# A change to a kernel

A Trainium2 kernel in Tile for eight cores. Each change is traced through the code before it is run; then its result is given, and at the end why.

## The inputs

From the reference program:

~~~python
D_MODEL = 2048
BATCH = 1
SEQ = 256
DEPTH = 2
N_MIXERS = 2
N_S5 = (DEPTH + 1) // 2
N_CONV = DEPTH // 2
S5_GROUP = 16
S5_GROUPS = D_MODEL // S5_GROUP
S5_STATE = 64
S5_CHUNK = 128
DT_MIN = 1e-3
DT_MAX = 1e-1
CONV_WIDTH = 31
D_FF = ((8 * D_MODEL + 3 * 256 - 1) // (3 * 256)) * 256
ALPHA = (2 * DEPTH) ** 0.25
BETA = (8 * DEPTH) ** -0.25
LN_EPS = 1e-5
N_MOD = 6
kernel_name = 'hybrid_s5_conformer_conv_deepnorm_adaln'
_drawn_inputs = setup_float32
def setup_float32(seed: int = 0) -> dict:
    key = jax.random.key(0)
    ks = jax.random.split(key, 24)
    f32 = jnp.float32
    D, G, P, I, F, W = D_MODEL, S5_GROUPS, S5_STATE, S5_GROUP, D_FF, CONV_WIDTH
    nrm = lambda k, shape, s: jax.random.normal(k, shape, f32) * s
    n_idx = jnp.arange(P, dtype=f32)
    return {
        'x': nrm(ks[0], (BATCH, SEQ, D), 1.0),
        'c': nrm(ks[1], (BATCH, D), 1.0),
        'ada_w': nrm(ks[2], (DEPTH, D, N_MOD * D), 0.1 * D ** -0.5),
        'ada_b': nrm(ks[3], (DEPTH, N_MOD * D), 0.01),
        'ln_g': 1.0 + nrm(ks[4], (DEPTH, 2, D), 0.01),
        'ln_b': nrm(ks[5], (DEPTH, 2, D), 0.01),
        's5_lam_re': -0.5 + nrm(ks[6], (N_S5, G, P), 0.01),
        's5_lam_im': math.pi * n_idx + nrm(ks[7], (N_S5, G, P), 0.01),
        's5_log_dt': jax.random.uniform(ks[8], (N_S5, G), f32, math.log(DT_MIN), math.log(DT_MAX)),
        's5_b_re': nrm(ks[9], (N_S5, G, P, I), (2 * I) ** -0.5),
        's5_b_im': nrm(ks[10], (N_S5, G, P, I), (2 * I) ** -0.5),
        's5_c_re': nrm(ks[11], (N_S5, G, I, P), (2 * P) ** -0.5),
        's5_c_im': nrm(ks[12], (N_S5, G, I, P), (2 * P) ** -0.5),
        's5_d': nrm(ks[13], (N_S5, D), 1.0),
        's5_w_glu': nrm(ks[14], (N_S5, D, 2 * D), BETA * D ** -0.5),
        'cv_w_pw1': nrm(ks[15], (N_CONV, D, 2 * D), D ** -0.5),
        'cv_w_dw': nrm(ks[16], (N_CONV, W, D), W ** -0.5),
        'cv_b_dw': nrm(ks[17], (N_CONV, D), 0.01),
        'cv_norm_g': 1.0 + nrm(ks[18], (N_CONV, D), 0.01),
        'cv_norm_b': nrm(ks[19], (N_CONV, D), 0.01),
        'cv_w_pw2': nrm(ks[20], (N_CONV, D, D), BETA * D ** -0.5),
        'ffn_w_gu': nrm(ks[21], (DEPTH, D, 2 * F), D ** -0.5),
        'ffn_w_down': nrm(ks[22], (DEPTH, F, D), BETA * F ** -0.5),
    }
def setup_float32(seed=0):
    import zlib
    import numpy as np
    out = dict(_drawn_inputs(seed))
    spreads = {}
    factors = {'ada_b': 6.92,
     'ln_g': 2.769,
     'ln_b': 2.701,
     's5_lam_re': 64.0,
     's5_lam_im': 64.0,
     's5_log_dt': 64.0,
     's5_b_re': 64.0,
     's5_b_im': 64.0,
     's5_c_re': 64.0,
     's5_c_im': 64.0,
     'cv_b_dw': 8.0,
     'cv_norm_g': 64.0,
     'cv_norm_b': 64.0}
    for name, (base, spread) in spreads.items():
        noise = np.random.default_rng([zlib.crc32(name.encode()), seed]).standard_normal(out[name].shape)
        drawn = base * np.exp(spread * noise) if base else spread * noise
        out[name] = __import__('jax').numpy.asarray(drawn.astype(out[name].dtype))
    for name, factor in factors.items():
        out[name] = (out[name] * factor).astype(out[name].dtype)
    return out
def setup_inputs():
    return {k: jnp.asarray(v).astype(jnp.bfloat16) for k, v in setup_float32(0).items()}
~~~

## The kernel

This version passes the check below. Parts that the changes do not touch are left out, as marked.

~~~python
import math
from concourse import bass, mybir
BF = mybir.dt.bfloat16
F32 = mybir.dt.float32
I32 = mybir.dt.int32
I16 = mybir.dt.int16
ALU = mybir.AluOpType
ACTF = mybir.ActivationFunctionType
AX = mybir.AxisListType
GROUPS = [list(range(8))]
CORES = ("core_a", "core_b", "hbm")
D = 2048
SEQ = 256
FF = 5632
FL = FF // 8
W = 31
ALPHA = 4 ** 0.25
EPS = 1e-5
T8 = 8
NC_ = 32
def input_shard_spec():
    return {
# ... lines 23 to 37 left out
    }
def kernel(tc, ins, outs):
    from contextlib import ExitStack
    with ExitStack() as es:
        es.enter_context(tc.manual_schedule(engines={mybir.EngineType.PE, mybir.EngineType.Pool, mybir.EngineType.DVE, mybir.EngineType.Activation}))
        _kernel(tc, ins, outs, es)
def _kernel(tc, ins, outs, es):
    nc = tc.nc
    V, S, G, PE, SP = nc.vector, nc.scalar, nc.gpsimd, nc.tensor, nc.sync
# ... lines 47 to 49 left out
    wpool = es.enter_context(tc.sbuf_pool(name="wts", bufs=1))
    psum = es.enter_context(tc.psum_pool(name="ps", bufs=1))
    def ct(shape, dt, name):
        return cpool.tile(shape, dt, name=name, tag=name)
    def st(shape, dt, tag, bufs=2):
        return spool.tile(shape, dt, name=tag, tag=tag, bufs=bufs)
    def mmps(shape=(128, 512), dt=F32):
        return psum.tile(list(shape), dt, name="mm", tag="mm", bufs=6)
    def auxps(shape=(128, 512), dt=F32):
        return psum.tile(list(shape), dt, name="aux", tag="aux", bufs=2)
    crow = ct([16, 128], BF, "crow")
    SP.dma_start(out=crow[:], in_=ins["c"][0].rearrange("(k p) -> k p", p=128))
    braw = ct([128, 2, 8, 16], BF, "braw")
    pid = SP.partition_id()
    identf = ct([128, 128], F32, "identf")
    G.memset(identf[:], 0.0)
    G.affine_select(out=identf[:], in_=identf[:], compare_op=ALU.not_equal, fill=1.0, base=0, pattern=[[-1, 128]], channel_multiplier=1)
    ident = ct([128, 128], BF, "ident")
    vrow = ct([128, 128], BF, "vrow")
    V.memset(vrow[:], 0.0)
    V.tensor_copy(ident[:], identf[:])
    NK = 41
    kvi = ct([128, NK], F32, "kvi")
    G.iota(kvi[:, 0:9], [[1, 9]], base=0, channel_multiplier=0, allow_small_or_imprecise_dtypes=True)
    G.iota(kvi[:, 9:41], [[8, 32]], base=0, channel_multiplier=0, allow_small_or_imprecise_dtypes=True)
    onesf = ct([128, 128], F32, "onesf")
    V.memset(onesf[:], 1.0)
    invd = ct([128, 1], F32, "invd")
    V.memset(invd[:], 1.0 / D)
    mhalf = ct([128, 1], F32, "mhalf")
    V.memset(mhalf[:], -0.5)
    ZC = st([128, 2, 2, 8, 8, 2, 16], BF, "big16", 1)
    Zp, CW = ZC[:, 0], ZC[:, 1]
    Cp = ct([128, 2, 8, 2, 16], BF, "Cp")
    V.memset(Cp[:], 0.0)
# ... lines 85 to 87 left out
    AHEAD = 700 * 1024
    gate = [None]
    def wload(out, in_):
        d = SP.dma_start(out=out, in_=in_)
        size = 2 * math.prod(out.shape)
        ahead = 0
        if gate[0] is not None:
            tc.add_manual_dep(d.ins, gate[0].ins.name, sync_dep, reason="exchange first")
            gate[0] = None
        for prev, n in reversed(hist):
            if ahead >= AHEAD:
                tc.add_manual_dep(d.ins, prev.ins.name, sync_dep, reason="dma queue depth")
                break
            ahead += n
        hist.append((d, size))
        return d
    dtrow = ct([8, 2], BF, "dtrow")
    S.dma_start(out=dtrow[:], in_=ins["s5_log_dt"][0].rearrange("(a e) -> a e", e=2))
    lamrow = ct([8, 2, 128], BF, "lamrow")
    S.dma_start(out=lamrow[:, 0, :], in_=ins["s5_lam_re"][0].rearrange("(a e) p -> a (e p)", e=2))
    S.dma_start(out=lamrow[:, 1, :], in_=ins["s5_lam_im"][0].rearrange("(a e) p -> a (e p)", e=2))
    craw = ct([128, 2, 2, 2, 64], BF, "craw")
    for ri, nm in enumerate(("s5_c_re", "s5_c_im")):
# ... lines 111 to 114 left out
    OFF = {}
    o = 24
    for nm, n in (("s5_d", 2), ("ln_g", 8), ("ln_b", 8), ("cv_b_dw", 2), ("cv_w_dw", 62), ("cv_norm_g", 2), ("cv_norm_b", 2)):
        OFF[nm] = o
        o += n
    def load_vrow():
        own = bass.ds(pid * 256, 256)
        SP.dma_start(out=vrow[0:24, :], in_=ins["ada_b"].rearrange("l (m n) -> (l m) n", m=6)[:, own].rearrange("a (j n) -> a j n", n=128))
        G.dma_start(out=vrow[24:26, :], in_=ins["s5_d"].rearrange("l (j n) -> (l j) n", n=128))
        for nm in ("ln_g", "ln_b"):
            SP.dma_start(out=vrow[OFF[nm] : OFF[nm] + 8, :], in_=ins[nm].rearrange("l t n -> (l t) n")[:, own].rearrange("a (j n) -> a j n", n=128))
        G.dma_start(out=vrow[OFF["cv_b_dw"] : OFF["cv_b_dw"] + 2, :], in_=ins["cv_b_dw"].rearrange("l (j n) -> (l j) n", n=128))
        G.dma_start(out=vrow[OFF["cv_w_dw"] : OFF["cv_w_dw"] + 62, :], in_=ins["cv_w_dw"].rearrange("l t (j n) -> (l t j) n", n=128))
    def slot():
        return wpool.tile([128, 3072], BF, name="w", tag="w", bufs=12)
    def mslot():
        return wpool.tile([128, 2048], BF, name="m", tag="m", bufs=MSLOTS)
    MSLOTS = 9
    def load_mat(src):
        ts = []
        src = src.rearrange("(k p) n -> p k n", p=128)
        for q in range(2):
            t = mslot()[:].rearrange("p (k n) -> p k n", k=8)
            for e in range(2):
                wload(t[:, 4 * e : 4 * e + 4], src[:, 8 * q + 4 * e : 8 * q + 4 * e + 4, :])
            ts.append(t)
        return lambda k, c: ts[k // 8][:, k % 8, 128 * c : 128 * c + 128]
    def load_ada(l, m):
        return load_mat(ins["ada_w"][l, :, bass.ds(pid * 256 + m * 2048, 256)])
    def load_cols(w, off):
        return load_mat(w[:, bass.ds(pid * 256 + off, 256)])
    def load_gu(l):
        ts = [slot()[:, 0:2816].rearrange("p (k n) -> p k n", k=2) for _ in range(8)]
        for parts in (((0, 0, 384), (1, 0, 448)), ((0, 384, 704), (1, 448, 704))):
            for q, t in enumerate(ts):
                for gv, a, b in parts:
                    src = ins["ffn_w_gu"][l, 256 * q : 256 * q + 256, bass.ds(pid * FL + gv * FF + a, b - a)]
                    wload(t[:, :, gv * FL + a : gv * FL + b], src.rearrange("(k p) n -> p k n", p=128))
        return ts
    def load_down(l):
        ts = []
        for q in range(4):
            t = slot()
            w = ins["ffn_w_down"][l, :, 512 * q : 512 * q + 512]
            for a, b in ((0, 3), (3, 5)):
                wload(t[:, 512 * a : 512 * b].rearrange("p (k n) -> p k n", k=b - a), w[64 + 128 * a : 64 + 128 * b].rearrange("(k p) n -> p k n", p=128))
            G.memset(t[0:64, 2560:3072], 0.0)
            wload(t[64:128, 2560:3072], w[0:64, :])
            ts.append(t)
        return ts
    SP.dma_start(out=braw[:, 0], in_=ins["s5_b_re"][0].rearrange("(a e) p i -> (e p) a i", e=2))
    SP.dma_start(out=braw[:, 1], in_=ins["s5_b_im"][0].rearrange("(a e) p i -> (e p) a i", e=2))
    w_sc = load_ada(0, 1)
    load_vrow()
    for nm in ("cv_norm_g", "cv_norm_b"):
# ... lines 170 to 189 left out
    V.tensor_tensor(out=lrt[:], in0=lam[:], in1=dt[:].unsqueeze(1).broadcast_to([128, 2, 8]), op=ALU.mult)
    bK = [128, NK, 8]
    tA, tB_, tC = (slot()[:].bitcast(F32) for _ in range(3))
    v3 = lambda t, i: t[:, 328 * i : 328 * i + 328].rearrange("p (k a) -> p k a", a=8)
    angr, Emag, ang, nr = (v3(tA, i) for i in range(4))
    sn, cs = v3(tB_, 0), v3(tB_, 1)
    MAGIC = 12582912.0
    CW1 = 6.28125
    CW2 = 2 * math.pi - CW1
    PI_ = 3.1415925
# ... lines 200 to 203 left out
        V.tensor_tensor(out=ang[:, k], in0=lrt[:, 1, :].unsqueeze(1).broadcast_to(sh_), in1=kb, op=ALU.mult)
        yield
        V.tensor_scalar(out=nr[:, k], in0=ang[:, k], scalar1=1.0 / (2 * math.pi), scalar2=MAGIC, op0=ALU.mult, op1=ALU.add)
        yield
        V.tensor_scalar(out=nr[:, k], in0=nr[:, k], scalar1=MAGIC, scalar2=None, op0=ALU.subtract)
        yield
        V.scalar_tensor_tensor(out=ang[:, k], in0=nr[:, k], scalar=-CW1, in1=ang[:, k], op0=ALU.mult, op1=ALU.add)
        yield
        V.scalar_tensor_tensor(out=ang[:, k], in0=nr[:, k], scalar=-CW2, in1=ang[:, k], op0=ALU.mult, op1=ALU.add)
        yield
        V.tensor_scalar(out=ang[:, k], in0=ang[:, k], scalar1=PI_, scalar2=-PI_, op0=ALU.min, op1=ALU.max)
    def tables_b(a, b):
        k = slice(a, b)
        S.activation(cs[:, k], ang[:, k], ACTF.Sin, scale=0.5)
        S.activation(sn[:, k], ang[:, k], ACTF.Sin)
        S.activation(cs[:, k], cs[:, k], ACTF.Square)
        V.tensor_scalar(out=cs[:, k], in0=cs[:, k], scalar1=-2.0, scalar2=1.0, op0=ALU.mult, op1=ALU.add)
    V.tensor_tensor(out=angr, in0=lrt[:, 0, :].unsqueeze(1).broadcast_to(bK), in1=kvi[:].unsqueeze(2).broadcast_to(bK), op=ALU.mult)
# ... lines 222 to 225 left out
    V.tensor_tensor(out=den[:], in0=lam[:], in1=lam[:], op=ALU.mult)
    next(ta)
    rden = ct([128, 8], F32, "rden")
    V.tensor_tensor(out=rden[:], in0=den[:, 0], in1=den[:, 1], op=ALU.add)
# ... lines 230 to 233 left out
    V.tensor_tensor(out=rl[:], in0=lam[:], in1=rden[:].unsqueeze(1).broadcast_to([128, 2, 8]), op=ALU.mult)
    next(ta)
    ch = ct([128, 16], F32, "ch")
    V.tensor_scalar(out=ch[:], in0=psc[:, 0:16], scalar1=0.5, scalar2=None, op0=ALU.mult)
    next(ta, None)
    cact = ct([128, 16], BF, "cact")
    V.scalar_tensor_tensor(out=cact[:], in0=cth[:], scalar=1.0, in1=ch[:], op0=ALU.add, op1=ALU.mult)
    tables_b(0, 9)
    pw = ct([128, 2, 9, 8], F32, "pw")
    V.tensor_tensor(out=pw[:, 1], in0=Emag[:, 0:9, :], in1=sn[:, 0:9, :], op=ALU.mult)
    V.tensor_tensor(out=pw[:, 0], in0=Emag[:, 0:9, :], in1=cs[:, 0:9, :], op=ALU.mult)
    pwx = st([128, 2, 9, 8, 16], BF, "gz1", 1)
    G.tensor_copy(pwx[:, 1], pw[:, 1].unsqueeze(3).broadcast_to([128, 9, 8, 16]))
    Mbd = st([128, 2, 8, 128], BF, "gz0", 1)
    G.memset(Mbd[:], 0.0)
    G.memset(CW[:, 0], 0.0)
    for ri in range(2):
        S.copy(craw[:, ri, :, 1, :], craw[:, ri, :, 0, :])
    S.copy(pwx[:, 0], pw[:, 0].unsqueeze(3).broadcast_to([128, 9, 8, 16]))
    ai1 = pw[:, 1, 1, :]
    am1 = ct([128, 8], F32, "am1")
    cf = ct([128, 2, 8], F32, "cf")
    tcf = ct([128, 2, 8], F32, "tcf")
    V.tensor_tensor(out=tcf[:, 0], in0=ai1, in1=rl[:, 1], op=ALU.mult)
    V.tensor_scalar(out=am1[:], in0=pw[:, 0, 1, :], scalar1=1.0, scalar2=None, op0=ALU.subtract)
    V.tensor_tensor(out=cf[:, 1], in0=ai1, in1=rl[:, 0], op=ALU.mult)
    V.tensor_tensor(out=cf[:, 0], in0=am1[:], in1=rl[:, 0], op=ALU.mult)
    V.tensor_tensor(out=tcf[:, 1], in0=am1[:], in1=rl[:, 1], op=ALU.mult)
    V.tensor_tensor(out=cf[:, 0], in0=cf[:, 0], in1=tcf[:, 0], op=ALU.add)
    V.tensor_tensor(out=cf[:, 1], in0=cf[:, 1], in1=tcf[:, 1], op=ALU.subtract)
    sB = [128, 8, 16]
    Bb = ct([128, 2, 8, 16], BF, "Bb")
    tB = [ct(sB, F32, f"tB{i}") for i in range(4)]
    cr_ = cf[:, 0].unsqueeze(2).broadcast_to(sB)
    ci_ = cf[:, 1].unsqueeze(2).broadcast_to(sB)
    V.tensor_tensor(out=tB[0][:], in0=braw[:, 0], in1=cr_, op=ALU.mult)
    V.tensor_tensor(out=tB[2][:], in0=braw[:, 1], in1=cr_, op=ALU.mult)
    V.tensor_tensor(out=tB[1][:], in0=braw[:, 1], in1=ci_, op=ALU.mult)
    V.tensor_tensor(out=tB[3][:], in0=braw[:, 0], in1=ci_, op=ALU.mult)
    V.tensor_tensor(out=Bb[:, 0], in0=tB[0][:], in1=tB[1][:], op=ALU.subtract)
    V.tensor_tensor(out=Bb[:, 1], in0=tB[2][:], in1=tB[3][:], op=ALU.add)
    def cmul(dst, pk, x, E, ri, two, h=None):
        aa = slice(0, 8) if h is None else slice(4 * h, 4 * h + 4)
        sZ = [128, 8, aa.stop - aa.start, 16]
        pbc = lambda q: pwx[:, q, pk : pk + 8, aa]
        xbc = lambda q: x[:, q, aa].unsqueeze(1).broadcast_to(sZ)
        E.tensor_tensor(out=two[:, 0, :, aa], in0=pbc(0), in1=xbc(ri), op=ALU.mult)
        E.tensor_tensor(out=two[:, 1, :, aa], in0=pbc(1), in1=xbc(1 - ri), op=ALU.mult)
        for e in range(2):
            pp = slice(64 * e, 64 * e + 64)
            f = lambda t: t.rearrange("p k a i -> p (k a) i") if h is None else t
            E.tensor_tensor(out=f(dst[pp, ri, :, aa, e]), in0=f(two[pp, 0, :, aa]), in1=f(two[pp, 1, :, aa]), op=ALU.subtract if ri == 0 else ALU.add)
    Cc = ct([128, 2, 8, 16], BF, "Cc")
    ps = auxps((128, 2, 2, 128), BF)
    for ri in range(2):
        for h in range(2):
            PE.transpose(ps[:, ri, h, :], craw[:, ri, h].rearrange("p d q -> p (d q)"), ident[:])
    for ri in range(2):
        for e in range(2):
            pp = slice(64 * e, 64 * e + 64)
            src = ps[pp, ri].rearrange("p h (a e o) -> p (h a) e o", a=4, e=2)[:, :, e, :]
            S.copy(Cc[pp, ri], src)
            S.mul(Cp[pp, ri, :, e], src, 1.0 - 2.0 * ri)
    ps = auxps()
    PE.matmul(ps[:, 0:128], lhsT=vrow[:], rhs=ident[:], start=True, stop=True)
    vec = ct([128, 128], F32, "vec")
    S.copy(vec[:], ps[:, 0:128])
    def vcol(nm, idx=0):
        return vec[:, OFF[nm] + 2 * idx : OFF[nm] + 2 * idx + 2]
    mods = [ct([128, 6, 2], F32, f"mod{l}") for l in range(2)]
    def gemv_mm(w):
        ps = auxps()
        for j in range(2):
            for k in range(16):
                PE.matmul(ps[:, j : j + 1], lhsT=w(k, j), rhs=cact[:, k : k + 1], start=(k == 0), stop=(k == 15))
        return ps
    def gemv_add(l, m, ps):
        V.tensor_tensor(out=mods[l][:, m, :], in0=ps[:, 0:2], in1=vec[:, 12 * l + 2 * m : 12 * l + 2 * m + 2], op=ALU.add)
        return mods[l][:, m, :]
    def gemv(l, m, w):
        return gemv_add(l, m, gemv_mm(w))
    def plus1(t, name, scale=1.0):
        r = ct([128, 2], F32, name)
        V.tensor_scalar(out=r[:], in0=t, scalar1=1.0, scalar2=scale, op0=ALU.add, op1=ALU.mult)
        return r
    def gb(l, which, sc1, sh, name):
        g = ct([128, 2], F32, name + "g")
        b = ct([128, 2], F32, name + "b")
        V.tensor_tensor(out=g[:], in0=vcol("ln_g", 2 * l + which), in1=sc1[:], op=ALU.mult)
        V.tensor_tensor(out=b[:], in0=vcol("ln_b", 2 * l + which), in1=sc1[:], op=ALU.mult)
        V.tensor_tensor(out=b[:], in0=b[:], in1=sh, op=ALU.add)
        return g, b
    env = {}
    H = 128
    FM = 264
    class Exchange:
        def __init__(self, tiles):
            self.t = tiles
            self.inc = {}
            self.cm = tc.collective(replica_groups=GROUPS, shared_outs=[t[:] for t in tiles], sems=len(tiles))
            self.cc = self.cm.__enter__()
        def trigger(self, i, in_, pattern="R p f -> S p R f"):
            kw = {"repeat": pattern} if pattern.startswith("R p f") else {"rearrange": pattern}
            self.inc[i] = self.cc.remote_dma_broadcast_einops(self.t[i][:], in_, remote_sem=self.cc.sems[i], **kw)
        def wait(self, i):
            self.cc.wait_inc(self.cc.sems[i], self.inc[i], acquire=[self.t[i][:]])
        def send(self, i, in_):
            self.trigger(i, in_)
            self.wait(i)
        def close(self):
            self.cm.__exit__(None, None, None)
    def square_of(z):
        sq = st([128, 2, H], F32, "sq")
        S.activation(sq[:], z, ACTF.Square)
        return sq
    def stats_mm(z, sq, dst):
        ps = auxps()
        for q, t in enumerate((z, sq[:])):
            for j in range(2):
                PE.matmul(ps[:, q : q + 1], lhsT=t[:, j, :], rhs=invd[:], start=(j == 0), stop=(j == 1))
        V.tensor_copy(dst, ps[:, 0:2])
    def token_stats(all_f32):
        mq = st([128, 2], F32, "smq")
        env["arrived"] = V.tensor_reduce(out=mq[:], in_=all_f32.rearrange("p r f -> p f r"), axis=AX.X, op=ALU.add)
        w = st([128, 1], F32, "nw")
        y = st([128, 1], F32, "ny")
        nm = st([128, 1], F32, "snm")
        V.scalar_tensor_tensor(out=w[:], in0=mq[:, 0:1], scalar=mq[:, 0:1], in1=mq[:, 1:2], op0=ALU.mult, op1=ALU.subtract)
        V.tensor_scalar(out=w[:], in0=w[:], scalar1=-1.0, scalar2=0.0, op0=ALU.mult, op1=ALU.max)
        V.tensor_scalar(out=w[:], in0=w[:], scalar1=EPS, scalar2=None, op0=ALU.add)
        G.tensor_tensor(out=y[:], in0=w[:], in1=mhalf[:], op=ALU.pow)
        V.scalar_tensor_tensor(out=nm[:], in0=mq[:, 0:1], scalar=-1.0, in1=y[:], op0=ALU.mult, op1=ALU.mult)
        return y, nm
    def spread(y, nm, dt_=F32):
        dg = st([128, 2, H], F32, "dg")
        V.tensor_scalar(out=dg[:, 0, :], in0=identf[:], scalar1=y[:], scalar2=None, op0=ALU.mult)
        V.tensor_scalar(out=dg[:, 1, :], in0=identf[:], scalar1=nm[:], scalar2=None, op0=ALU.mult)
        ps = auxps()
        PE.matmul(ps[:, 0:256], lhsT=onesf[:], rhs=dg[:].rearrange("p a t -> p (a t)"), start=True, stop=True)
        ab = st([128, 2, H], dt_, "ab" if dt_ == F32 else "abb", 2)
        S.copy(ab[:], ps[:, 0:256].rearrange("p (a t) -> p a t", a=2))
        return ab
    def new_msg(gp, bp, hf):
        msg = st([128, FM], I16, "msg")
        if hf == 0:
            m = msg[:, 0:260].bitcast(BF).rearrange("p (j n) -> p j n", j=2)
            V.tensor_copy(m[:, :, 128], gp[:])
            V.tensor_copy(m[:, :, 129], bp[:])
        else:
            V.memset(msg[:, 0:260].rearrange("p (j n) -> p j n", j=2)[:, :, 128:130], 0)
        return msg
    def fill_msg(msg, z, gp):
        for j in range(2):
            V.tensor_scalar(out=msg[:, 130 * j : 130 * j + 128].bitcast(BF), in0=z[:, j, :], scalar1=gp[:, j : j + 1], scalar2=None, op0=ALU.mult)
    def mstat(t):
        return t[..., 260:264].bitcast(F32)
    def zk(zall, hf, k):
        r, j = divmod(k, 2)
        n = 130 if hf == 0 else 128
        return zall[:, r, 130 * j : 130 * j + n].bitcast(BF)
    def ztiles():
        return [st([128, 8, FM], I16, f"gz{h}", 1) for h in range(2)]
    def ytiles():
        return [st([128, 8, 256], BF, f"gy{h}", 1) for h in range(2)]
    def alpha_gb(l, which, name):
        g = ct([128, 2], F32, name + "ga")
        b = ct([128, 2], F32, name + "ba")
        V.tensor_scalar(out=g[:], in0=vcol("ln_g", 2 * l + which), scalar1=ALPHA, scalar2=None, op0=ALU.mult)
        V.tensor_scalar(out=b[:], in0=vcol("ln_b", 2 * l + which), scalar1=ALPHA, scalar2=None, op0=ALU.mult)
        return g, b
    def ln_own(z, ab, g, b):
        sh_ = [128, 2, H]
        t = st(sh_, F32, "lnt")
        ax = st(sh_, F32, "ax")
        V.tensor_tensor(out=t[:], in0=z[:], in1=ab[:, 0, :].unsqueeze(1).broadcast_to(sh_), op=ALU.mult)
        V.tensor_tensor(out=t[:], in0=t[:], in1=ab[:, 1, :].unsqueeze(1).broadcast_to(sh_), op=ALU.add)
        for j in range(2):
            S.activation(ax[:, j, :], t[:, j, :], ACTF.Identity, scale=g[:, j : j + 1], bias=b[:, j : j + 1])
        return ax
    def fold2(ps, ab, ex):
        sh_ = [128, 2, H]
        t = st(sh_, F32, "ft", 3)
        V.tensor_tensor(out=t[:], in0=ps[:, :, 0:128], in1=ab[:, 0, :].unsqueeze(1).broadcast_to(sh_), op=ALU.mult)
        for q in range(2):
            V.scalar_tensor_tensor(out=t[:, q, :], in0=ab[:, 1, :], scalar=ex[:, q, 0:1], in1=t[:, q, :], op0=ALU.mult, op1=ALU.add)
        return t
    def exb(l, n):
        return ct([128, n, 2, 2], F32, l)
    def pair_ps(w=130):
        return mmps()[:, 0 : 2 * w].rearrange("p (q n) -> p q n", q=2)
    def ffn(l, gu, dn, zall, sts, z_in, out_stage, late, side=lambda: None, mid=None):
        ga, ba = alpha_gb(l, 0, f"f{l}")
        ex = exb(f"fex{l}", 6)
        abs_, hids = [], []
        for hf in range(2):
# ... lines 429 to 435 left out
            def gu_tile(i):
                p = pair_ps()
                if i < 5:
                    for gv in range(2):
                        c0 = gv * (FL + 64) + 128 * i
                        for k in range(16):
                            PE.matmul(p[:, gv, 0:n], lhsT=gu[k // 2][:, k % 2, c0 : c0 + 128], rhs=zk(zall[hf], hf, k), start=(k == 0), stop=(k == 15))
                else:
                    for k in range(16):
                        PE.matmul(p[:, 0, 0:n], lhsT=gu[k // 2][:, k % 2, 640:768], rhs=zk(zall[hf], hf, k), start=(k == 0), stop=(k == 15))
                return p
# ... lines 447 to 471 left out
            for i in range(1, 6):
                epi(i, gu_tile(i))
                if hf == 0 and i == 2:
                    late()
                side()
        pin, out = ytiles(), ztiles()
        X = Exchange(pin + out)
        def down(hf):
            pout = st([128, 8, 2, H], BF, "pout", 2)
            for q in range(4):
                p = mmps()
                for a in range(4):
                    for k in range(6):
                        PE.matmul(p[:, 128 * a : 128 * a + 128], lhsT=dn[q][:, 512 * k + 128 * a : 512 * k + 128 * a + 128], rhs=hids[hf][:, k, :], start=(k == 0), stop=(k == 5))
                dst = pout[:, 2 * q : 2 * q + 2].rearrange("p r j t -> p (r j t)")
                if q % 2 == 0:
                    V.tensor_copy(dst, p[:])
                else:
                    S.copy(dst, p[:])
            X.trigger(hf, pout[:].rearrange("p r j t -> p r (j t)"), "R p S f -> S p R f")
        down(0)
        axs = [ln_own(z_in[hf], abs_[hf], ga, ba) for hf in range(2)]
        down(1)
        X.wait(0)
        zs = [out_stage(0, X, out, pin[0], axs[0])]
        X.wait(1)
        zs.append(out_stage(1, X, out, pin[1], axs[1]))
        X.wait(2)
        s0 = token_stats(mstat(out[0]))
        X.trigger(3, zs[1][1][:])
        zs = [z[0] for z in zs]
        def rest():
            X.wait(3)
            X.close()
            return token_stats(mstat(out[1]))
        if mid is None:
            return out, [s0], zs, rest
        mid(0, out[0], s0)
        mid(1, out[1], rest())
    def collect(pin, ax, gtf1):
        p = mmps()
        for r in range(8):
            PE.matmul(p[:, 0:256], lhsT=ident[:], rhs=pin[:, r, :], start=(r == 0), stop=(r == 7))
        z = st([128, 2, H], F32, "z", 3)
        for j in range(2):
            V.scalar_tensor_tensor(out=z[:, j, :], in0=p[:, 128 * j : 128 * j + 128], scalar=gtf1[:, j : j + 1], in1=ax[:, j, :], op0=ALU.mult, op1=ALU.add)
        return z
    rho = ct([128, 8, NC_], F32, "rho")
    S.copy(rho[:], Emag[:, 8, :].unsqueeze(2).broadcast_to([128, 8, NC_]))
    G.memset(rho[:, :, 0:1], 0.0)
    cwt = [slot()[:, 0:2048].rearrange("p (q k a i) -> p q k a i", q=2, k=8, a=8) for _ in range(2)]
    cmul(CW, 1, Cc, G, 1, cwt[1])
    G.memset(vpad[:], 0.0)
    ps = auxps((128, 2, 256), BF)
    for j in range(2):
        for tb in range(2):
            PE.transpose(ps[:, j, 128 * tb : 128 * tb + 128], xtok[:, tb, 128 * j : 128 * j + 128], ident[:])
    xT = ct([128, 2, 256], BF, "xT")
    S.copy(xT[:], ps[:])
    u32 = ct([128, 2, 256], F32, "u32")
    ub = ct([128, 2, 256], BF, "ub")
    WinT = [st([128, 2, 8, 128], BF, "pout", 2) for _ in range(2)]
    wps = []
    def win_t(ri):
        for h in range(2):
            ps = mmps((128, 8, 128), BF)
            for k in range(8):
                PE.transpose(ps[:, k, :], Zp[:, ri, k, 4 * h : 4 * h + 4].rearrange("p a e i -> p (a e i)"), ident[:])
            wps.append(ps)
    cmul(Zp, 0, Bb, V, 0, st([128, 2, 8, 8, 16], BF, "gy0", 1))
    psc_ = gemv_mm(w_sc)
    win_t(0)
    psh_ = gemv_mm(w_sh)
    for h in range(2):
        S.copy(WinT[h][:, 0], wps[h][:])
    cmul(Zp, 0, Bb, V, 1, st([128, 2, 8, 8, 16], BF, "gy1", 1))
    sc1 = plus1(gemv_add(0, 1, psc_), "sc1_0")
    sh = gemv_add(0, 0, psh_)
    for j in range(2):
        V.tensor_scalar(out=ub[:, j, :], in0=xT[:, j, :], scalar1=sc1[:, j : j + 1], scalar2=sh[:, j : j + 1], op0=ALU.mult, op1=ALU.add)
# ... lines 552 to 554 left out
    for _ in tables_a(9, 41):
# ... lines 556 to 567 left out
        dst = Ssb.rearrange("p r (h g) c -> p g h r c", g=4)[:, g4]
# ... lines 569 to 578 left out
    for gp in range(8):
        h, g4 = divmod(gp, 4)
        for k in range(8):
            for ri in range(2):
                PE.matmul(
                    psMv[32 * g4 : 32 * g4 + 32, h, k, :],
                    lhsT=Zp[:, ri, k, gp].rearrange("p e i -> p (e i)"),
# ... lines 586 to 588 left out
    for g4 in range(4):
        pp = slice(32 * g4, 32 * g4 + 32)
        S.copy(Mbd[pp, :, :, 32 * g4 : 32 * g4 + 32].rearrange("p h k o -> p (h k) o"),
               psMv[pp].rearrange("p h k o -> p (h k) o"))
    cosT = cs[:, 9:41, :].rearrange("p c a -> p a c")
    sinT = sn[:, 9:41, :].rearrange("p c a -> p a c")
    sR = [128, 8, NC_]
    rr = [tC[:, 256 * i : 256 * i + 256].rearrange("p (a c) -> p a c", a=8) for i in range(4)]
    r1, r2, r3, r4 = rr
    G.tensor_tensor(out=r2, in0=Ssb[:, 1], in1=sinT, op=ALU.mult)
    V.tensor_tensor(out=r1, in0=Ssb[:, 0], in1=cosT, op=ALU.mult)
    V.tensor_tensor(out=r3, in0=Ssb[:, 1], in1=cosT, op=ALU.mult)
    V.tensor_tensor(out=r4, in0=Ssb[:, 0], in1=sinT, op=ALU.mult)
    V.tensor_tensor(out=r3, in0=r3, in1=r4, op=ALU.subtract)
    V.tensor_tensor(out=r1, in0=r1, in1=r2, op=ALU.add)
    Gs = tC[:, 1024:1536].rearrange("p (r a c) -> p r a c", r=2, a=8)
    fl = lambda t: t.rearrange("p a c -> p (a c)")
    V.tensor_tensor_scan(out=fl(Gs[:, 1]), data0=fl(rho[:]), data1=fl(r3), initial=0.0, op0=ALU.mult, op1=ALU.add)
    V.tensor_tensor_scan(out=fl(Gs[:, 0]), data0=fl(rho[:]), data1=fl(r1), initial=0.0, op0=ALU.mult, op1=ALU.add)
    q1, q2, q3, q4 = rr
    G.tensor_tensor(out=q2, in0=Gs[:, 1], in1=sinT, op=ALU.mult)
    V.tensor_tensor(out=q3, in0=Gs[:, 1], in1=cosT, op=ALU.mult)
    V.tensor_tensor(out=q1, in0=Gs[:, 0], in1=cosT, op=ALU.mult)
    V.tensor_tensor(out=q4, in0=Gs[:, 0], in1=sinT, op=ALU.mult)
    Hb = ct([128, 2, 8, NC_], BF, "Hb")
    V.tensor_tensor(out=Hb[:, 0], in0=q1, in1=q2, op=ALU.subtract)
    V.scalar_tensor_tensor(out=Hb[:, 1], in0=q3, scalar=-1.0, in1=q4, op0=ALU.mult, op1=ALU.subtract)
    for h in range(2):
        cmul(CW, 1, Cc, V, 0, cwt[0], h)
    psg_ = gemv_mm(w_gt)
    psf_ = gemv_mm(load_ada(0, 4))
    glu_v = load_cols(ins["s5_w_glu"][0], 0)
    glu_g = load_cols(ins["s5_w_glu"][0], 2048)
    w_shf = load_ada(0, 3)
    yt = ytiles()
    X = Exchange(yt)
    ysend = ct([128, 2, 256], BF, "ysend")
    pys = []
    for h in range(2):
        py = mmps()
        pyv = py[:, 0:256].rearrange("p (c s) -> p c s", s=T8)
        pys.append((py, pyv))
        for k in range(T8):
            PE.matmul(pyv[:, :, k:T8], lhsT=Mbd[:, h, k, :], rhs=ubv[:, h, :, 0 : T8 - k], start=(k == 0), stop=False, skip_group_check=True)
    for ri, h in ((1, 0), (1, 1), (0, 0), (0, 1)):
        py, pyv = pys[h]
# ... lines 635 to 644 left out
        py, pyv = pys[h]
        y = st([128, 256], F32, "ft", 3)
        V.scalar_tensor_tensor(out=y[:], in0=u32[:, h, :], scalar=vcol("s5_d")[:, h : h + 1], in1=py[:, 0:256], op0=ALU.mult, op1=ALU.add)
# ... lines 648 to 655 left out
    g1, b1 = gb(0, 0, plus1(sc, "sc1_0f"), sh, "gb0f")
    glu = [[pair_ps(128) for j in range(2)] for hf in range(2)]
    def glu_mm(hf, j, jj, first, last):
        for q, w in enumerate((glu_v, glu_g)):
            for r in range(8):
                PE.matmul(glu[hf][j][:, q, :], lhsT=w(2 * r + jj, j), rhs=yt[jj][:, r, 128 * hf : 128 * hf + 128], start=(first and r == 0 and q == 0), stop=(last and r == 7), skip_group_check=True)
    zall = ztiles()
    zs, msgs, sqs = [], [], []
    def glu_epi(hf):
        z = st([128, 2, H], F32, "z", 3)
        for j in range(2):
            p = glu[hf][j]
            th = st([128, H], F32, "th")
            S.activation(th[:], p[:, 1, :], ACTF.Tanh, scale=0.5)
            V.scalar_tensor_tensor(out=th[:], in0=th[:], scalar=1.0, in1=p[:, 0, :], op0=ALU.add, op1=ALU.mult)
            V.scalar_tensor_tensor(out=z[:, j, :], in0=th[:], scalar=hg[:, j : j + 1], in1=ax0[:, j, 128 * hf : 128 * hf + 128], op0=ALU.mult, op1=ALU.add)
        zs.append(z)
    def pre_send(hf, z, gp, bp):
        sq = square_of(z[:])
        msg = new_msg(gp, bp, hf)
        fill_msg(msg, z, gp)
        stats_mm(z[:], sq, mstat(msg[:]))
        return msg
    X = Exchange(zall)
# ... lines 680 to 692 left out
    sts = [token_stats(mstat(zall[0]))]
    X.trigger(1, msg[:])
    def late():
        X.wait(1)
        X.close()
        sts.append(token_stats(mstat(zall[1])))
    def mod_filler(l, m, name):
        def f():
            env[name] = gemv(l, m, load_ada(l, m))
        return f
    diag = st([128, 2, W, 128], BF, "big16", 1)
    todo = [(j, t) for j in range(2) for t in range(W)]
    def diag_some():
# ... lines 706 to 713 left out
        if n == 6:
            env["gt1"] = plus1(gemv(0, 5, w_gtf), "gt1_0f")
        elif n == 7:
            env["sc"] = gemv(1, 1, w11)
        elif n == 8:
            sh = gemv(1, 0, w10)
            env["gb"] = gb(0, 1, plus1(env["sc"], "sc1_1"), sh, "gb1m")
        elif n == 9:
            env["gt"] = gemv(1, 2, w12)
        elif n == 10:
            env["scf"] = gemv(1, 4, w14)
    def out0(hf, X, out, pin, ax):
        g1, b1 = env["gb"]
        z = collect(pin, ax, env["gt1"])
        msg = pre_send(hf, z, g1, b1)
        if hf == 0:
            X.trigger(2, msg[:])
        return z, msg
    gu0, dn0 = load_gu(0), load_down(0)
    w_gtf = load_ada(0, 5)
    w11, w10, w12, w14 = (load_ada(1, m) for m in (1, 0, 2, 4))
    pw1 = [load_cols(ins["cv_w_pw1"][0], 0), load_cols(ins["cv_w_pw1"][0], 2048)]
    zall, sts, zs, rest = ffn(0, gu0, dn0, zall, sts, zs, out0, late, diag_some)
    assert not todo
    gt, scf = env["gt"], env["scf"]
    gate[0] = env["arrived"]
    w_shf = load_ada(1, 3)
    pw2 = load_mat(ins["cv_w_pw2"][0])
    gu1 = load_gu(1)
    gt1 = plus1(gt, "gt1_1")
    ex = exb("pex", 2)
    hb = ct([128, 2], F32, "hb")
    abs_ = []
    def pw1_mm(hf, j):
        n = 130 if hf == 0 else 128
        p = pair_ps()
        for q in range(2):
            for k in range(16):
                PE.matmul(p[:, q, 0:n], lhsT=pw1[q](k, j), rhs=zk(zall[hf], hf, k), start=(k == 0), stop=(k == 15))
        return p
    def pw1_epi(hf, j, p):
        ab = abs_[hf]
        if hf == 0:
            V.tensor_copy(ex[:, j], p[:, :, 128:130])
            V.tensor_scalar(out=hb[:, j : j + 1], in0=ex[:, j, 1, 1:2], scalar1=0.5, scalar2=None, op0=ALU.mult)
        t = fold2(p, ab, ex[:, j])
        th = st([128, H], F32, "th")
        S.activation(th[:], t[:, 1, :], ACTF.Tanh, scale=0.5, bias=hb[:, j : j + 1])
        V.tensor_scalar(out=th[:], in0=th[:], scalar1=0.5, scalar2=0.5, op0=ALU.mult, op1=ALU.add)
        o = W - 1 + 128 * hf
        V.scalar_tensor_tensor(out=vpad[:, j, o : o + 128], in0=t[:, 0, :], scalar=ex[:, j, 0, 1:2], in1=th[:], op0=ALU.add, op1=ALU.mult)
    pp0 = pw1_mm(0, 0)
    abs_.append(spread(*sts[0]))
    pw1_epi(0, 0, pp0)
    pw1_epi(0, 1, pw1_mm(0, 1))
    sts.append(rest())
    pp0 = pw1_mm(1, 0)
    abs_.append(spread(*sts[1]))
    pw1_epi(1, 0, pp0)
    pw1_epi(1, 1, pw1_mm(1, 1))
    xa = alpha_gb(0, 1, "x2")
    w_gtf = load_ada(1, 5)
    dn1 = load_down(1)
    ct_ = [st([128, 8, 2], F32, f"cst{h}", 1) for h in range(2)]
    cvt = ytiles()
    zall = ztiles()
    X = Exchange(ct_ + cvt + zall)
    def conv_mm(hf, j):
        pc = mmps()
        for t in range(W):
            PE.matmul(pc[:, 0:128], lhsT=diag[:, j, t, :], rhs=vpad[:, j, 128 * hf + t : 128 * hf + t + 128], start=(t == 0), stop=(t == W - 1))
        return pc
    def conv_epi(cv, sq, j, pc):
        b = vcol("cv_b_dw")[:, j : j + 1]
        S.activation(sq[:, j, :], pc[:, 0:128], ACTF.Square, bias=b)
        V.tensor_scalar(out=cv[:, j, :], in0=pc[:, 0:128], scalar1=b, scalar2=None, op0=ALU.add)
    cvs, sqs = [], []
    for hf in range(2):
        cvs.append(st([128, 2, H], F32, "cv"))
        sqs.append(st([128, 2, H], F32, "sq"))
    def conv_stats(hf):
        m = st([128, 2], F32, "smsg")
        stats_mm(cvs[hf][:], sqs[hf], m[:])
        X.trigger(hf, m[:])
    for j in range(2):
        conv_epi(cvs[0], sqs[0], j, conv_mm(0, j))
    pc = conv_mm(1, 0)
    conv_stats(0)
    conv_epi(cvs[1], sqs[1], 0, pc)
    conv_epi(cvs[1], sqs[1], 1, conv_mm(1, 1))
    shf = gemv(1, 3, w_shf)
    g1, b1 = gb(1, 0, plus1(scf, "sc1_1f"), shf, "gb1f")
    conv_stats(1)
    axs = [ln_own(zs[hf], abs_[hf], *xa) for hf in range(2)]
    def norm(hf):
        X.wait(hf)
        ab = spread(*token_stats(ct_[hf][:]))
        sh_ = [128, 2, H]
        cv = cvs[hf]
        V.tensor_tensor(out=cv[:], in0=cv[:], in1=ab[:, 0, :].unsqueeze(1).broadcast_to(sh_), op=ALU.mult)
        V.tensor_tensor(out=cv[:], in0=cv[:], in1=ab[:, 1, :].unsqueeze(1).broadcast_to(sh_), op=ALU.add)
        m = st([128, 2, H], BF, "cvm")
        for j in range(2):
            S.activation(m[:, j, :], cv[:, j, :], ACTF.Silu, scale=vcol("cv_norm_g")[:, j : j + 1], bias=vcol("cv_norm_b")[:, j : j + 1])
        X.trigger(2 + hf, m[:].rearrange("p j t -> p (j t)"))
    norm(0)
    gtf = gemv(1, 5, w_gtf)
    norm(1)
    zs = []
    def res(hf):
        X.wait(2 + hf)
        p = [mmps(), mmps()]
        for j in range(2):
            for k in range(16):
                PE.matmul(p[j][:, 0:128], lhsT=pw2(k, j), rhs=cvt[hf][:, k // 2, 128 * (k % 2) : 128 * (k % 2) + 128], start=(k == 0), stop=(k == 15))
        z = st([128, 2, H], F32, "z", 3)
        for j in range(2):
            V.scalar_tensor_tensor(out=z[:, j, :], in0=p[j][:, 0:128], scalar=gt1[:, j : j + 1], in1=axs[hf][:, j, :], op0=ALU.mult, op1=ALU.add)
        zs.append(z)
        msg = pre_send(hf, z, g1, b1)
        X.trigger(4 + hf, msg[:])
    res(0)
    res(1)
    X.wait(4)
    sts = [token_stats(mstat(zall[0]))]
    def late():
        X.wait(5)
        X.close()
        sts.append(token_stats(mstat(zall[1])))
    gt1 = plus1(gtf, "gt1_1f")
    gbo = st([128, 2, 2048], BF, "big16", 1)
    for i, nm_ in enumerate(("ln_g", "ln_b")):
        S.dma_start(out=gbo[:, i, :], in_=ins[nm_][1, 1:2, :].broadcast_to([128, 2048]))
    def out1(hf, X, out, pin, ax):
        z = collect(pin, ax, gt1)
        sq = square_of(z[:])
        zb = st([128, 2, H], BF, "zb")
        V.tensor_copy(zb[:], z[:])
        msg = st([128, FM], I16, "msg")
        V.memset(msg[:, 256:260], 0)
        ps = auxps((128, 256), BF)
        for j in range(2):
            PE.transpose(ps[:, 128 * j : 128 * j + 128], zb[:, j, :], ident[:])
        V.tensor_copy(msg[:, 0:256].bitcast(BF), ps[:])
        stats_mm(z[:], sq, mstat(msg[:]))
        if hf == 0:
            X.trigger(2, msg[:])
        return z, msg
    def fin(hf, t, ss):
        y, nm = ss
        ot = st([128, 8, 256], BF, "pout", 2)
        for c in range(4):
            rr = slice(2 * c, 2 * c + 2)
            S.activation(ot[:, rr], t[:, rr, 0:256].bitcast(BF), ACTF.Identity, scale=y[:], bias=nm[:])
            gv = lambda i: gbo[:, i, 512 * c : 512 * c + 512].rearrange("p (r n) -> p r n", n=256)
            V.tensor_tensor(out=ot[:, rr], in0=ot[:, rr], in1=gv(0), op=ALU.mult)
            V.tensor_tensor(out=ot[:, rr], in0=ot[:, rr], in1=gv(1), op=ALU.add)
            if c % 2 == 1:
                rr = slice(2 * c - 2, 2 * c + 2)
                SP.dma_start(out=outs[0][0, 128 * hf : 128 * hf + 128, 512 * c - 512 : 512 * c + 512].rearrange("p (r n) -> p r n", n=256), in_=ot[:, rr])
    ffn(1, gu1, dn1, zall, sts, zs, out1, late, mid=fin)
~~~

## The check

Each version is built for the chip and then run in the instruction-level simulator with its race detector on. The run must end, and the outputs must be finite and agree with the reference within bounds. A version can fail by a data race, a semaphore race, a deadlock, NaN or inf, wrong values, a read of memory that it has not written, or a refusal by the build. The simulator fills memory that was never written with NaN and refuses most reads of bytes that still belong to an earlier tile. Tile gives a tile its slot at its first write; tiles of one tag take their slots in the order in which the code first writes them, while other ready work may be reordered; a deadlock over slots is found when the kernel is built.

## Change 1, to the kernel above

~~~diff
--- before.py
+++ after.py
@@ -74,8 +74,9 @@
     G.iota(kvi[:, 9:41], [[8, 32]], base=0, channel_multiplier=0, allow_small_or_imprecise_dtypes=True)
     onesf = ct([128, 128], F32, "onesf")
     V.memset(onesf[:], 1.0)
-    invd = ct([128, 1], F32, "invd")
-    V.memset(invd[:], 1.0 / D)
+    invd = ct([128, 2], F32, "invd")
+    V.memset(invd[:, 0:1], 1.0 / D)
+    V.memset(invd[:, 1:2], -1.0 / D)
     mhalf = ct([128, 1], F32, "mhalf")
     V.memset(mhalf[:], -0.5)
     ZC = st([128, 2, 2, 8, 8, 2, 16], BF, "big16", 1)
@@ -325,7 +326,7 @@
         return g, b
     env = {}
     H = 128
-    FM = 264
+    FM = 266
     class Exchange:
         def __init__(self, tiles):
             self.t = tiles
@@ -348,26 +349,23 @@
         return sq
     def stats_mm(z, sq, dst):
         ps = auxps()
-        for q, t in enumerate((z, sq[:])):
+        for q, n, t in ((0, 2, z), (2, 1, sq[:])):
             for j in range(2):
-                PE.matmul(ps[:, q : q + 1], lhsT=t[:, j, :], rhs=invd[:], start=(j == 0), stop=(j == 1))
-        V.tensor_copy(dst, ps[:, 0:2])
+                PE.matmul(ps[:, q : q + n], lhsT=t[:, j, :], rhs=invd[:, 0:n], start=(j == 0), stop=(j == 1))
+        V.tensor_copy(dst, ps[:, 0:3])
     def token_stats(all_f32):
-        mq = st([128, 2], F32, "smq")
+        mq = st([128, 3], F32, "smq", 4)
         env["arrived"] = V.tensor_reduce(out=mq[:], in_=all_f32.rearrange("p r f -> p f r"), axis=AX.X, op=ALU.add)
         w = st([128, 1], F32, "nw")
-        y = st([128, 1], F32, "ny")
-        nm = st([128, 1], F32, "snm")
-        V.scalar_tensor_tensor(out=w[:], in0=mq[:, 0:1], scalar=mq[:, 0:1], in1=mq[:, 1:2], op0=ALU.mult, op1=ALU.subtract)
-        V.tensor_scalar(out=w[:], in0=w[:], scalar1=-1.0, scalar2=0.0, op0=ALU.mult, op1=ALU.max)
-        V.tensor_scalar(out=w[:], in0=w[:], scalar1=EPS, scalar2=None, op0=ALU.add)
+        y = st([128, 1], F32, "ny", 4)
+        V.scalar_tensor_tensor(out=w[:], in0=mq[:, 0:1], scalar=mq[:, 1:2], in1=mq[:, 2:3], op0=ALU.mult, op1=ALU.add)
+        V.tensor_scalar(out=w[:], in0=w[:], scalar1=0.0, scalar2=EPS, op0=ALU.max, op1=ALU.add)
         G.tensor_tensor(out=y[:], in0=w[:], in1=mhalf[:], op=ALU.pow)
-        V.scalar_tensor_tensor(out=nm[:], in0=mq[:, 0:1], scalar=-1.0, in1=y[:], op0=ALU.mult, op1=ALU.mult)
-        return y, nm
-    def spread(y, nm, dt_=F32):
+        return y[:], mq[:, 1:2]
+    def spread(y, neg, dt_=F32):
         dg = st([128, 2, H], F32, "dg")
-        V.tensor_scalar(out=dg[:, 0, :], in0=identf[:], scalar1=y[:], scalar2=None, op0=ALU.mult)
-        V.tensor_scalar(out=dg[:, 1, :], in0=identf[:], scalar1=nm[:], scalar2=None, op0=ALU.mult)
+        V.tensor_scalar(out=dg[:, 0, :], in0=identf[:], scalar1=y, scalar2=None, op0=ALU.mult)
+        V.tensor_scalar(out=dg[:, 1, :], in0=identf[:], scalar1=y, scalar2=neg, op0=ALU.mult, op1=ALU.mult)
         ps = auxps()
         PE.matmul(ps[:, 0:256], lhsT=onesf[:], rhs=dg[:].rearrange("p a t -> p (a t)"), start=True, stop=True)
         ab = st([128, 2, H], dt_, "ab" if dt_ == F32 else "abb", 2)
@@ -386,7 +384,7 @@
         for j in range(2):
             V.tensor_scalar(out=msg[:, 130 * j : 130 * j + 128].bitcast(BF), in0=z[:, j, :], scalar1=gp[:, j : j + 1], scalar2=None, op0=ALU.mult)
     def mstat(t):
-        return t[..., 260:264].bitcast(F32)
+        return t[..., 260:266].bitcast(F32)
     def zk(zall, hf, k):
         r, j = divmod(k, 2)
         n = 130 if hf == 0 else 128
@@ -496,9 +494,9 @@
         zs = [out_stage(0, X, out, pin[0], axs[0])]
         X.wait(1)
         zs.append(out_stage(1, X, out, pin[1], axs[1]))
+        X.trigger(3, zs[1][1][:])
         X.wait(2)
         s0 = token_stats(mstat(out[0]))
-        X.trigger(3, zs[1][1][:])
         zs = [z[0] for z in zs]
         def rest():
             X.wait(3)
@@ -736,9 +734,9 @@
     zall, sts, zs, rest = ffn(0, gu0, dn0, zall, sts, zs, out0, late, diag_some)
     assert not todo
     gt, scf = env["gt"], env["scf"]
-    gate[0] = env["arrived"]
     w_shf = load_ada(1, 3)
     pw2 = load_mat(ins["cv_w_pw2"][0])
+    gate[0] = env["arrived"]
     gu1 = load_gu(1)
     gt1 = plus1(gt, "gt1_1")
     ex = exb("pex", 2)
@@ -762,19 +760,13 @@
         V.tensor_scalar(out=th[:], in0=th[:], scalar1=0.5, scalar2=0.5, op0=ALU.mult, op1=ALU.add)
         o = W - 1 + 128 * hf
         V.scalar_tensor_tensor(out=vpad[:, j, o : o + 128], in0=t[:, 0, :], scalar=ex[:, j, 0, 1:2], in1=th[:], op0=ALU.add, op1=ALU.mult)
-    pp0 = pw1_mm(0, 0)
+    pp = pw1_mm(0, 0)
     abs_.append(spread(*sts[0]))
-    pw1_epi(0, 0, pp0)
+    pw1_epi(0, 0, pp)
     pw1_epi(0, 1, pw1_mm(0, 1))
     sts.append(rest())
-    pp0 = pw1_mm(1, 0)
-    abs_.append(spread(*sts[1]))
-    pw1_epi(1, 0, pp0)
-    pw1_epi(1, 1, pw1_mm(1, 1))
     xa = alpha_gb(0, 1, "x2")
-    w_gtf = load_ada(1, 5)
-    dn1 = load_down(1)
-    ct_ = [st([128, 8, 2], F32, f"cst{h}", 1) for h in range(2)]
+    ct_ = [st([128, 8, 3], F32, f"cst{h}", 1) for h in range(2)]
     cvt = ytiles()
     zall = ztiles()
     X = Exchange(ct_ + cvt + zall)
@@ -792,19 +784,9 @@
         cvs.append(st([128, 2, H], F32, "cv"))
         sqs.append(st([128, 2, H], F32, "sq"))
     def conv_stats(hf):
-        m = st([128, 2], F32, "smsg")
+        m = st([128, 3], F32, "smsg")
         stats_mm(cvs[hf][:], sqs[hf], m[:])
         X.trigger(hf, m[:])
-    for j in range(2):
-        conv_epi(cvs[0], sqs[0], j, conv_mm(0, j))
-    pc = conv_mm(1, 0)
-    conv_stats(0)
-    conv_epi(cvs[1], sqs[1], 0, pc)
-    conv_epi(cvs[1], sqs[1], 1, conv_mm(1, 1))
-    shf = gemv(1, 3, w_shf)
-    g1, b1 = gb(1, 0, plus1(scf, "sc1_1f"), shf, "gb1f")
-    conv_stats(1)
-    axs = [ln_own(zs[hf], abs_[hf], *xa) for hf in range(2)]
     def norm(hf):
         X.wait(hf)
         ab = spread(*token_stats(ct_[hf][:]))
@@ -816,8 +798,25 @@
         for j in range(2):
             S.activation(m[:, j, :], cv[:, j, :], ACTF.Silu, scale=vcol("cv_norm_g")[:, j : j + 1], bias=vcol("cv_norm_b")[:, j : j + 1])
         X.trigger(2 + hf, m[:].rearrange("p j t -> p (j t)"))
+    pp = pw1_mm(1, 0)
+    pc = conv_mm(0, 0)
+    abs_.append(spread(*sts[1]))
+    pw1_epi(1, 0, pp)
+    conv_epi(cvs[0], sqs[0], 0, pc)
+    pc = conv_mm(0, 1)
+    pp = pw1_mm(1, 1)
+    w_gtf = load_ada(1, 5)
+    dn1 = load_down(1)
+    conv_epi(cvs[0], sqs[0], 1, pc)
+    conv_stats(0)
+    pw1_epi(1, 1, pp)
+    shf = gemv(1, 3, w_shf)
+    g1, b1 = gb(1, 0, plus1(scf, "sc1_1f"), shf, "gb1f")
+    conv_epi(cvs[1], sqs[1], 0, conv_mm(1, 0))
     norm(0)
-    gtf = gemv(1, 5, w_gtf)
+    conv_epi(cvs[1], sqs[1], 1, conv_mm(1, 1))
+    conv_stats(1)
+    axs = [ln_own(zs[hf], abs_[hf], *xa) for hf in range(2)]
     norm(1)
     zs = []
     def res(hf):
@@ -840,15 +839,19 @@
         X.wait(5)
         X.close()
         sts.append(token_stats(mstat(zall[1])))
-    gt1 = plus1(gtf, "gt1_1f")
+    def gtf_late():
+        n = env["side1"] = env.get("side1", 0) + 1
+        if n == 10:
+            env["gt1b"] = plus1(gemv(1, 5, w_gtf), "gt1_1f")
     gbo = st([128, 2, 2048], BF, "big16", 1)
     for i, nm_ in enumerate(("ln_g", "ln_b")):
         S.dma_start(out=gbo[:, i, :], in_=ins[nm_][1, 1:2, :].broadcast_to([128, 2048]))
     def out1(hf, X, out, pin, ax):
-        z = collect(pin, ax, gt1)
+        z = collect(pin, ax, env["gt1b"])
         sq = square_of(z[:])
         zb = st([128, 2, H], BF, "zb")
-        V.tensor_copy(zb[:], z[:])
+        for j in range(2):
+            V.tensor_scalar(out=zb[:, j, :], in0=z[:, j, :], scalar1=vcol("ln_g", 3)[:, j : j + 1], scalar2=None, op0=ALU.mult)
         msg = st([128, FM], I16, "msg")
         V.memset(msg[:, 256:260], 0)
         ps = auxps((128, 256), BF)
@@ -860,15 +863,24 @@
             X.trigger(2, msg[:])
         return z, msg
     def fin(hf, t, ss):
-        y, nm = ss
+        y, neg = ss
         ot = st([128, 8, 256], BF, "pout", 2)
+        pf = [mmps((128, 2, 256)) for _ in range(4)]
+        row = lambda i, c: gbo[:, i, 512 * c : 512 * c + 512].rearrange("p (r n) -> p r n", n=256)
+        dm = st([128, 128], BF, "dm")
+        S.mul(dm[:], ident[:], neg)
+        for c in range(4):
+            PE.matmul(pf[c][:], lhsT=ident[:], rhs=t[:, 2 * c : 2 * c + 2, 0:256].bitcast(BF), start=True, stop=False)
+        for c in range(4):
+            PE.matmul(pf[c][:], lhsT=dm[:], rhs=row(0, c), start=False, stop=True)
         for c in range(4):
             rr = slice(2 * c, 2 * c + 2)
-            S.activation(ot[:, rr], t[:, rr, 0:256].bitcast(BF), ACTF.Identity, scale=y[:], bias=nm[:])
-            gv = lambda i: gbo[:, i, 512 * c : 512 * c + 512].rearrange("p (r n) -> p r n", n=256)
-            V.tensor_tensor(out=ot[:, rr], in0=ot[:, rr], in1=gv(0), op=ALU.mult)
-            V.tensor_tensor(out=ot[:, rr], in0=ot[:, rr], in1=gv(1), op=ALU.add)
-            if c % 2 == 1:
+            if c % 2 == 0:
+                S.activation(ot[:, rr], pf[c][:], ACTF.Copy, scale=y)
+            else:
+                V.scalar_tensor_tensor(out=ot[:, rr], in0=pf[c][:], scalar=y, in1=row(1, c), op0=ALU.mult, op1=ALU.add)
+                r0 = slice(2 * c - 2, 2 * c)
+                V.tensor_tensor(out=ot[:, r0], in0=ot[:, r0], in1=row(1, c - 1), op=ALU.add)
                 rr = slice(2 * c - 2, 2 * c + 2)
-                SP.dma_start(out=outs[0][0, 128 * hf : 128 * hf + 128, 512 * c - 512 : 512 * c + 512].rearrange("p (r n) -> p r n", n=256), in_=ot[:, rr])
-    ffn(1, gu1, dn1, zall, sts, zs, out1, late, mid=fin)
+                (S if hf == 1 and c == 3 else SP).dma_start(out=outs[0][0, 128 * hf : 128 * hf + 128, 512 * c - 512 : 512 * c + 512].rearrange("p (r n) -> p r n", n=256), in_=ot[:, rr])
+    ffn(1, gu1, dn1, zall, sts, zs, out1, late, gtf_late, mid=fin)
~~~

### Trace

1. Hunks, in diff order.
 - `invd` becomes [128, 2], columns 1/D and -1/D.
 - `FM` 264 to 266: tags `msg`, `gz0`, `gz1`.
 - `stats_mm` gives three columns; `token_stats` uses `smq` [128, 3] with 4 bufs, `ny` with 4, drops `snm`, and returns APs; `spread` uses two pointer scalars.
 - `mstat` covers 260:266.
 - In `ffn`, `X.trigger(3, ...)` moves above `X.wait(2)`.
 - `gate[0]` is set after the `w_shf` and `pw2` loads.
 - The half-1 `pw1_mm`/`pw1_epi` calls and the `w_gtf`, `dn1` loads move below the new `Exchange`; `ct_` is [128, 8, 3].
 - The conv section is reordered: `norm(0)` now precedes `conv_stats(1)` and `axs`.
 - `gemv(1, 5, w_gtf)` moves into `gtf_late`, the side callback.
 - `out1` folds `ln_g` into `zb`; `fin` uses four `mm` banks, a `dm` tile and a new epilogue.

2. Statistics. `for q, n, t in ((0, 2, z), (2, 1, sq[:]))` writes `ps[:, 0:2]` with lhsT of 128 tokens and rhs `invd[:, 0:2]`, giving mean and -mean. The second group writes `ps[:, 2:3]`. Could the second start disturb the first? The Trainium skill's PSUM page says a first matmul clears written bits over the bank, not data; the first group has already done both j trips, so its data stand. `w` = mean * (-mean) + E[z²], then `max 0` and `+ EPS`: the variance, as before. Both `invd` columns are written by memsets early.

3. Message width. A row is 266 int16 = 532 bytes; the stats start at byte 520 and hold 12 bytes, both multiples of 4. In `new_msg`/`fill_msg`, columns 0:260 are filled for both halves (128:130 of each 130 block by copies or the memset). In `out1`, 0:256, 256:260 and 260:266 are written. No hole. The `gz1` tag already holds `pwx` at 4608 bytes, above 8 * 532 = 4256; `gz0` grows by 32. The SBUF growth is a few hundred bytes; part of the allocations is unprinted, so no total is formed.

4. `spread`: `scalar1=y, scalar2=neg`, both fp32 [128, 1], satisfying the Vector page's rule that two pointer scalars share a dtype. The product is y * (-mean), the old `nm`. Tags `smq` and `ny` with 4 bufs cover at least the two pairs held in `sts`.

5. Trigger 3 before wait 2. `zs[1][1]` is complete after `out_stage(1, ...)`; index 3 has its own semaphore, and `X.wait(3)` stays in `rest`. No wait is removed, and nothing needed for trigger 3 comes from wait 2. This closes.

6. Loads. `m` has 9 slots. After `pw1` (4 tiles), `w_shf` (2) and `pw2` (2), `w_gtf` needs one slot more than the one left, so a `pw1` tile must go. The load now stands after `pp = pw1_mm(1, 1)`, the last reader of `pw1`. Tag `w`: 8 `gu1` plus 4 `dn1` equals 12, with `dn0` finished. The gate dependency now sits on the first `gu1` load and points to an earlier reduce. These close.

7. Names behind the moved `pw1_mm`. Its body, unchanged, reads `rhs=zk(zall[hf], hf, k)`; `zall` is looked up when the function is called. In the new order `zall = ztiles()` runs first, then `X = Exchange(ct_ + cvt + zall)`, and only then `pp = pw1_mm(1, 0)`. Does `zall[1]` still mean the layer-0 message tile? No: it is the new `gz1` tile, whose data arrive from `X.trigger(4 + hf, msg[:])` in `res(1)`, much later. So `pw1_mm(1, 0)` and `pw1_mm(1, 1)` read a tile that no message has reached, in a slot last used by `out[1]`. This is a fault of kind G, if execution gets there.

8. Tag `ab`. The line is `ab = st([128, 2, H], dt_, "ab" if dt_ == F32 else "abb", 2)`: two slots. Who holds them after layer 0's FFN? `abs_.append(spread(*sts[0]))` is one, `abs_.append(spread(*sts[1]))` the second. Readers of both: `fold2` in `pw1_epi`, and `axs = [ln_own(zs[hf], abs_[hf], *xa) for hf in range(2)]`. A third `ab` tile is made in `norm(0)`: `ab = spread(*token_stats(ct_[hf][:]))`, first written by `S.copy(ab[:], ...)`.
 Old order: `axs` came before `norm(0)`, so both earlier tiles were released on VectorE before the third was needed. New order: `norm(0)`, then `conv_epi(cvs[1], sqs[1], 1, ...)`, `conv_stats(1)`, and only then `axs`.

9. Can `ln_own` run ahead of `norm(0)` anyway? `tc.manual_schedule(engines={... DVE, ... Activation})` lists VectorE and ScalarE, so their streams stay as the code writes them; the Trainium skill's PSUM page also calls both queues strict FIFO. Walk through it:
 - ScalarE reaches the third `S.copy(ab[:])` and needs a slot.
 - Slots: #0 `abs_[0]`, #1 `abs_[1]`; neither is released until its `ln_own` multiply and add on VectorE.
 - VectorE first has, within `norm(0)`, `V.tensor_tensor(out=cv[:], in0=cv[:], in1=ab[:, 0, :]...)`, which needs that third copy.
 - `ln_own` sits behind it on VectorE.
 The copy waits for `ln_own`, `ln_own` waits behind the multiply, and the multiply waits for the copy. No other `ab` holder can yield a slot: the FFN's own local `abs_` tiles had their last `ln_own` inside `ffn`. The cycle holds on every schedule and does not depend on data.

10. Remaining conv order. `conv_mm(0, 1)` needs `pw1_epi(0, 1)`, done; `conv_mm(1, 0)` follows `pw1_epi(1, 0, pp)`, and `conv_mm(1, 1)` follows `pw1_epi(1, 1, pp)`. The outstanding `mm` tiles at any point stay under six.

11. `gtf_late`. The printed loop calls `side()` for i = 1..5 in each of two halves: ten calls, so `n == 10` occurs and `env["gt1b"]` exists before `out1`. `w_gtf` at that call is the layer-1 load. Other `side` calls may lie in the unprinted part of `ffn`; `diag_some` also uses n = 10.

12. `fin`. `pf[c]` is 2 * 256 * 4 = 2048 bytes, one bank, and four of six are used. `ident` times g*z plus `dm` times the `ln_g` row gives g*(z - mean); scaling by y and adding `ln_b` restores the norm. `vcol("ln_g", 3)` is layer 1, second norm. `scalar_tensor_tensor` has one PSUM tensor input, which is legal. For c = 1 the stores cover `ot` rows 0:4 and columns 0:1024; for c = 3, rows 4:8 and the rest. bf16 rounding of -mean is small.

13. Weighing. Two faults stand: the late-bound `zall` (step 7) and the `ab` slot cycle (steps 8 and 9). The cycle is a slot deadlock, which is found when the kernel is built, before the simulator could refuse the stale read. The residual doubt is whether reading a tile before its data arrive is rejected while tracing, which would put G first. The forecast is a deadlock over the two `ab` slots at build.

Verdict before the run: it deadlocks (chance of passing: 3 in 100).

### Result

The version deadlocked.

~~~text
concourse.bass_interp.DeadlockException: Deadlock detected!
Tile ab_2776 (needed by I-2777, InstTensorCopy from kernel.py::372) is waiting for a slot of tag 'ab' (without tag= or offset=, a tile's tag is its name) of pool 'scr' (bufs=2); all of that tag's slots are held by ab_2418, ab_2567.
If the tiles on a line above must be live at the same time, raise bufs= for their tag or give some of them another tag.
Core 0, ins I-2778, InstTensorTensor from kernel.py::795 deadlocked waiting for instruction I-2777, InstTensorCopy from kernel.py::372 to complete in instruction I-2778
Core 0, ins I-2779, InstTensorTensor from kernel.py::796 deadlocked waiting for instruction I-2777, InstTensorCopy from kernel.py::372 to complete in instruction I-2779
Core 0, ins I-2779, InstTensorTensor from kernel.py::796 deadlocked waiting for instruction I-2778, InstTensorTensor from kernel.py::795 to complete in instruction I-2779
Core 0, ins I-2781, InstActivation from kernel.py::799 deadlocked waiting for instruction I-2779, InstTensorTensor from kernel.py::796 to complete in instruction I-2781
Core 0, ins I-2781, InstActivation from kernel.py::799 deadlocked waiting for instruction I-2777, InstTensorCopy from kernel.py::372 to start in instruction I-2781
Core 0, ins I-2782, InstActivation from kernel.py::799 deadlocked waiting for instruction I-2779, InstTensorTensor from kernel.py::796 to complete in instruction I-2782
Core 0, ins I-2782, InstActivation from kernel.py::799 deadlocked waiting for instruction I-2781, InstActivation from kernel.py::799 to start in instruction I-2782
Core 0, ins I-2783, InstRemoteDMABroadcastHostgenTriggerAnt from kernel.py::338 deadlocked waiting for instruction I-2781, InstActivation from kernel.py::799 to complete in instruction I-2783
Core 0, ins I-2783, InstRemoteDMABroadcastHostgenTriggerAnt from kernel.py::338 deadlocked waiting for instruction I-2782, InstActivation from kernel.py::799 to complete in instruction I-2783
[cut]
~~~

## Trying a fix

Steps 8 and 9 found it: `ab_2418` and `ab_2567` are the two `abs_` tiles, `ab_2776` is that of `norm(0)`, and I-2778 is its blocked multiply. `axs` must precede `norm(0)`, which costs no space. For step 7's rebound `zall`, the new tiles go after `pw1_mm(1, 1)`.

~~~diff
--- before.py
+++ after.py
@@ -768,7 +768,4 @@
     xa = alpha_gb(0, 1, "x2")
     ct_ = [st([128, 8, 3], F32, f"cst{h}", 1) for h in range(2)]
-    cvt = ytiles()
-    zall = ztiles()
-    X = Exchange(ct_ + cvt + zall)
     def conv_mm(hf, j):
         pc = mmps()
@@ -806,4 +803,7 @@
     pc = conv_mm(0, 1)
     pp = pw1_mm(1, 1)
+    cvt = ytiles()
+    zall = ztiles()
+    X = Exchange(ct_ + cvt + zall)
     w_gtf = load_ada(1, 5)
     dn1 = load_down(1)
@@ -814,8 +814,8 @@
     g1, b1 = gb(1, 0, plus1(scf, "sc1_1f"), shf, "gb1f")
     conv_epi(cvs[1], sqs[1], 0, conv_mm(1, 0))
+    axs = [ln_own(zs[hf], abs_[hf], *xa) for hf in range(2)]
     norm(0)
     conv_epi(cvs[1], sqs[1], 1, conv_mm(1, 1))
     conv_stats(1)
-    axs = [ln_own(zs[hf], abs_[hf], *xa) for hf in range(2)]
     norm(1)
     zs = []
~~~

Both `ln_own` calls now stand before the third `ab` copy, so two slots suffice. All four `pw1_mm` calls see layer 0's messages, and the exchange opens after their last read, as in the passing kernel, yet before `conv_stats(0)` sends. No tile or slot is added. The risk left is a fault that the deadlock hid, in the unprinted side calls, the wider messages or the new epilogue in `fin`; the counts traced there make a pass likely. Chance of passing: 85 in 100.

The patched version passed the check.

The pass confirms that the patched order builds and computes right values; it was not run on a chip. The patch cures both faults. It gives up part of the change: `axs` again precedes `norm(0)`, and the new exchange opens only after the last `pw1_mm`. A third buf for `ab` would be another place to mend the slots, at 1024 bytes a partition. The two moves were run together, so neither is proven alone.

## Why change 1 failed

The check states that a tile gets its slot at its first write, and Tile frees a slot only after all accessors of the tile in it. The last reader of the tile whose slot a new tile needs must therefore not wait, through data or through an engine's fixed order, for the new tile's first write. Here `ln_own` stood on VectorE behind the multiply in `norm(0)`, which waits for the third copy. Before the change `axs` stood ahead of `norm(0)`, so both slots were free in time.

The second fault follows from Python's rule that a closure looks up its name when it is called. Before the change all four `pw1_mm` calls stood ahead of the rebinding of `zall`.

On a chip. The build stops while the instructions are being ordered, so no program exists and nothing reaches a chip.

The trace in hindsight. Steps 8 and 9 decided it. Step 9's remark that the tiles local to `ffn` are finished there, and step 11's count of `side()` calls, rest partly on left-out lines. The doubt in step 13 is settled: ordering stopped on the slots, and no refusal of a read came before it. The outcome of step 7's late-bound `zall` was never seen alone, because the deadlock hid it; the patched version removes it together with the slot cycle.

To carry over. When a call that allocates a tile of a small tag moves ahead of readers of earlier tiles of that tag, list the tiles of that tag still live and check that the last readers of the one whose slot it needs do not wait, through data or through an engine's fixed order, for the new tile's first write; also check which tile a closure's name means at each moved call.
